# A change to a kernel

A Trainium2 kernel in Tile for eight cores. Each change is traced through the code before it is run; then its result is given, and at the end why.

## The inputs

From the reference program:

~~~python
D_MODEL = 1024
BATCH = 1
SEQ = 256
DEPTH = 1
HEAD_DIM = 64
N_HEADS_NA = 8
N_HEADS_DIL = 8
D_NA = N_HEADS_NA * HEAD_DIM
D_DIL = N_HEADS_DIL * HEAD_DIM
D_MIX = D_NA + D_DIL
GRID_W = 64
NA_ROWS_MAX = 8
NA_COLS = 16
DIL_CONFIGS = ((128, 1), (512, 4), (2048, 16))
Q_BLOCK = 128
PEER_HEADS = 8
PEER_NKEYS = 128
PEER_N = PEER_NKEYS * PEER_NKEYS
PEER_DKEY = 256
PEER_TOPK = 16
PEER_TOKEN_BLOCK = 128
EPS = 1e-6
kernel_name = "hybrid_na_dilated_peer_block"
_drawn_inputs = setup_float32
def setup_float32(seed: int = 0) -> dict:
    key = jax.random.key(0)
    ks = jax.random.split(key, 16)
    f32 = jnp.float32
    L, D = DEPTH, D_MODEL
    def nrm(k, shape, std):
        return jax.random.normal(k, shape, f32) * std
    return {
        "x": nrm(ks[0], (BATCH, SEQ, D), 1.0),
        "c": nrm(ks[1], (BATCH, D), 1.0),
        "ada_w": nrm(ks[2], (L, D, 6 * D), 0.5 * D ** -0.5),
        "ada_b": nrm(ks[3], (L, 6 * D), 0.01),
        "norm1_g": 1.0 + nrm(ks[4], (L, D), 0.02),
        "w_in": nrm(ks[5], (L, D, 3 * D_MIX), D ** -0.5),
        "na_rpb": nrm(ks[6], (L, N_HEADS_NA, 2 * NA_ROWS_MAX - 1, 2 * NA_COLS - 1), 0.1),
        "out_norm_na_g": 1.0 + nrm(ks[7], (L, D_NA), 0.02),
        "out_norm_dil_g": 1.0 + nrm(ks[8], (L, D_DIL), 0.02),
        "w_out": nrm(ks[9], (L, D_MIX, D), D_MIX ** -0.5),
        "norm2_g": 1.0 + nrm(ks[10], (L, D), 0.02),
        "peer_wq": nrm(ks[11], (L, D, PEER_HEADS * PEER_DKEY), D ** -0.5),
        "peer_subkeys": nrm(ks[12], (L, 2, PEER_NKEYS, PEER_DKEY // 2), (PEER_DKEY // 2) ** -0.5),
        "peer_u": nrm(ks[13], (L, PEER_N, D), D ** -0.5),
        "peer_v": nrm(ks[14], (L, PEER_N, D), 1.0),
        "final_g": 1.0 + nrm(ks[15], (D,), 0.02),
    }
def setup_float32(seed=0):
    import zlib
    import numpy as np
    out = dict(_drawn_inputs(seed))
    spreads = {}
    factors = {'norm1_g': 4.169,
     'na_rpb': 2.865,
     'out_norm_na_g': 69.623,
     'out_norm_dil_g': 71.765,
     'final_g': 23.04,
     'norm2_g': 17.964}
    for name, (base, spread) in spreads.items():
        noise = np.random.default_rng([zlib.crc32(name.encode()), seed]).standard_normal(out[name].shape)
        drawn = base * np.exp(spread * noise) if base else spread * noise
        out[name] = __import__('jax').numpy.asarray(drawn.astype(out[name].dtype))
    for name, factor in factors.items():
        out[name] = (out[name] * factor).astype(out[name].dtype)
    return out
def setup_inputs():
    return {k: jnp.asarray(v).astype(jnp.bfloat16) for k, v in setup_float32(0).items()}
~~~

## The kernel

This version passes the check below. Parts that the changes do not touch are left out, as marked.

~~~python
from contextlib import ExitStack
import numpy as np
import ml_dtypes
import concourse.bass as bass
import concourse.tile as tile
from concourse import mybir
F32 = mybir.dt.float32
F16 = mybir.dt.float16
BF16 = mybir.dt.bfloat16
I32 = mybir.dt.int32
U16 = mybir.dt.uint16
AF = mybir.ActivationFunctionType
OP = mybir.AluOpType
AX = mybir.AxisListType
GROUPS = [list(range(8))]
NEG = -1.0e30
EPS = 1e-6
def input_shard_spec():
    eight = ("core_a", "core_b", "hbm")
    return {
        "c": (None, eight),
        "ada_w": (None, eight, None),
        "na_rpb": (None, eight, None, None),
        "peer_wq": (None, None, eight),
    }
def _bias_table():
    bf = ml_dtypes.bfloat16
    pos = np.arange(256)
    dist = np.abs(pos[:, None] - pos[None, :])
    mult = (dist <= 64) * 1.0 + (dist % 4 == 0) + (dist % 16 == 0)
# ... lines 31 to 34 left out
    hi = dil.astype(bf)
    lo = np.where(dil > -1e29, dil - hi.astype(np.float32), 0.0).astype(bf)
# ... lines 37 to 42 left out
def kernel(tc, ins, outs):
# ... lines 44 to 46 left out
    pid = nc.partition_id()
    v, s, g, pe, sy = nc.vector, nc.scalar, nc.gpsimd, nc.tensor, nc.sync
    ET = mybir.EngineType
    def after(inst, dep, why="bulk load behind an exchange"):
        tc.add_manual_dep(inst.ins, dep.ins.name,
                          mybir.DependencyInfo(mybir.DependencyClass.Sync, mybir.DependencyReason.DATA), reason=why)
        return inst
    with ExitStack() as st:
        cst = st.enter_context(tc.sbuf_pool(name="cst", bufs=1))
        big = st.enter_context(tc.sbuf_pool(name="big", bufs=1))
        wk = st.enter_context(tc.sbuf_pool(name="wk", bufs=1))
        rot = st.enter_context(tc.sbuf_pool(name="rot", bufs=2))
        upl = st.enter_context(tc.sbuf_pool(name="upl", bufs=5))
        pst = st.enter_context(tc.psum_pool(name="pst", bufs=2))
        psm = st.enter_context(tc.psum_pool(name="psm", bufs=2))
        psg = st.enter_context(tc.psum_pool(name="psg", bufs=2))
        st.enter_context(tc.manual_schedule(engines={ET.PE, ET.Activation, ET.DVE, ET.SP}))
        def exchange(dst, src, **pat):
            with tc.collective(replica_groups=GROUPS, shared_outs=[dst], sems=1) as cc:
                (recv,) = cc.sems
                inc = cc.remote_dma_broadcast_einops(dst, src, remote_sem=recv, **pat)
                cc.wait_inc(recv, inc, acquire=[dst])
        def exchanges(items):
            with tc.collective(replica_groups=GROUPS, shared_outs=[i[0] for i in items], sems=len(items)) as cc:
                incs = [cc.remote_dma_broadcast_einops(d, x, remote_sem=sem, **pat)
                        for (d, x, pat), sem in zip(items, cc.sems)]
                for (d, x, pat), sem, inc in zip(items, cc.sems, incs):
                    cc.wait_inc(sem, inc, acquire=[d])
        s.preload_act_table_set("natural_log_exp_and_others")
        ct = cst.tile([128, 1], BF16, name="ct")
        sy.dma_start(out=ct[:], in_=ins["c"].rearrange("o p -> p o"))
        xown = cst.tile([32, 1024], BF16, name="xown")
        sy.dma_start(out=xown[:], in_=ins["x"][0, bass.ds(pid * 32, 32), :])
        adaw = big.tile([128, 6144], BF16, name="adaw", tag="adaw")
        adsrc = ins["ada_w"][0]
        sy.dma_start(out=adaw[:, 0:2048], in_=adsrc[:, 0:2048])
        win = big.tile([128, 8, 6, 64], BF16, name="win", tag="r3")
        wsrc = ins["w_in"].rearrange("o (k p) (c n) -> p (o k) c n", p=128, n=512)
        def load_win(a):
            return [sy.dma_start(out=win[:, :, 2 * a + b, :], in_=wsrc[:, :, 3 * b + a, bass.ds(pid * 64, 64)])
                    for b in range(2)]
        load_win(0)
        dif = cst.tile([128, 128], I32, name="dif")
        g.iota(dif[:], pattern=[[1, 128]], base=0, channel_multiplier=-1)
        sumi = cst.tile([128, 128], I32, name="sumi")
        g.iota(sumi[:], pattern=[[1, 128]], base=0, channel_multiplier=1)
        vrow = cst.tile([80, 128], BF16, name="vrow")
        g.dma_start(out=vrow[0:48, :], in_=ins["ada_b"].rearrange("o (k p) -> (o k) p", p=128))
        g.dma_start(out=vrow[48:56, :], in_=ins["norm1_g"].rearrange("o (k p) -> (o k) p", p=128))
        zero = cst.tile([128, 512], BF16, name="zero")
        v.memset(zero[:], 0.0)
        def warm(n):
            wp = psg.tile([128, 512], F32, name="wp", tag="g")
            for _ in range(n):
                pe.matmul(wp[:], lhsT=zero[:, 0:128], rhs=zero[:], start=True, stop=True)
        warm(5)
        identb = cst.tile([128, 128], BF16, name="identb")
        v.tensor_scalar(out=identb[:], in0=dif[:], scalar1=0, scalar2=None, op0=OP.is_equal)
        ident16 = cst.tile([128, 128], F16, name="ident16")
        v.tensor_copy(out=ident16[:], in_=identb[:])
        ones = cst.tile([128, 128], BF16, name="ones")
        v.memset(ones[:], 1.0 / 1024)
        epst = cst.tile([128, 1], F32, name="epst")
        v.memset(epst[:], EPS)
        g.dma_start(out=vrow[56:64, :], in_=ins["norm2_g"].rearrange("o (k p) -> (o k) p", p=128))
        g.dma_start(out=vrow[64:72, :], in_=ins["final_g"].rearrange("(k p) -> k p", p=128))
        g.dma_start(out=vrow[72:80, 0:64], in_=ins["out_norm_na_g"].rearrange("o (k p) -> (o k) p", p=64))
        g.dma_start(out=vrow[72:80, 64:128], in_=ins["out_norm_dil_g"].rearrange("o (k p) -> (o k) p", p=64))
        iota7 = cst.tile([128, 128], I32, name="iota7")
        g.iota(iota7[:], pattern=[[1, 128]], base=0, channel_multiplier=0)
        code = cst.tile([128, 78], I32, name="code")
        g.iota(code[:, 0:32], pattern=[[1, 32]], base=0, channel_multiplier=0)
        g.iota(code[:, 32:42], pattern=[[16, 2], [1, 5]], base=32, channel_multiplier=0)
        g.iota(code[:, 42:78], pattern=[[16, 12], [1, 3]], base=64, channel_multiplier=0)
        iotaA = cst.tile([128, 16, 16], F16, name="iotaA")
        g.iota(iotaA[:], pattern=[[1, 16], [0, 16]], base=0, channel_multiplier=0,
               allow_small_or_imprecise_dtypes=True)
        sg = cst.tile([128, 1], F32, name="sg")
# ... lines 125 to 128 left out
        sc16 = cst.tile([128, 1], F16, name="sc16")
        v.tensor_tensor(out=sc16[:], in0=sg[:], in1=ct[:], op=OP.mult)
        def rpow(dst, ss):
            t = rot.tile(list(ss.shape), F32, name="lnt")
            s.activation(out=t[:], in_=ss, func=AF.Ln, bias=epst[0:ss.shape[0], :])
            s.activation(out=dst, in_=t[:], func=AF.Exp, scale=-0.5)
        def over_t(ap, n=8):
            return ap.unsqueeze(2).broadcast_to([128, n, 32])
        def over_k(ap, n=8):
            return ap.unsqueeze(1).broadcast_to([128, n, 32])
        def colsum(ps, src, weights, ks):
            sq = rot.tile([128, len(ks), 32], BF16, name="sq")
            s.activation(out=sq[:], in_=src, func=AF.Square)
            for i, k in enumerate(ks):
                pe.matmul(ps[:], lhsT=weights[:], rhs=sq[:, i, :], start=(k == 0), stop=(k == 7))
        xoT = pst.tile([128, 8, 32], BF16, name="xoT", tag="t")
        for k in range(8):
            pe.transpose(xoT[:, k, :], xown[:, 128 * k:128 * k + 128], identb[0:32, 0:32])
        xTs = wk.tile([128, 8, 32], F32, name="xTs")
        cs1 = psm.tile([128, 32], F32, name="cs1", tag="m")
        colsum(cs1, xoT[:], ones, range(8))
        v.tensor_copy(out=xTs[:], in_=xoT[:])
        r0 = wk.tile([128, 32], F32, name="r0")
        rpow(r0[:], cs1[:])
        xnT = wk.tile([128, 8, 32], F16, name="xnT")
        v.tensor_tensor(out=xnT[:], in0=xTs[:], in1=over_k(r0[:]), op=OP.mult)
        xall = big.tile([128, 8, 8, 32], F16, name="xall", tag="r1")
        x_exchange = (xall[:].rearrange("p r c t -> p r (c t)"), xnT[:].rearrange("p c t -> p (c t)"),
                      dict(repeat="R p f -> S p R f"))
        v.tensor_scalar(out=sumi[:], in0=sumi[:], scalar1=127, scalar2=None, op0=OP.bitwise_and)
        flip = cst.tile([128, 128], BF16, name="flip")
        v.tensor_scalar(out=flip[:], in0=sumi[:], scalar1=63, scalar2=None, op0=OP.is_equal)
        blk = cst.tile([128, 128], BF16, name="blk")
        v.memset(blk[:], 0.0)
        v.memset(blk[0:64, 0:64], 1.0 / 512)
        v.memset(blk[64:128, 64:128], 1.0 / 512)
        vps = pst.tile([128, 80], BF16, name="vps", tag="t")
        pe.transpose(vps[:], vrow[:], identb[0:80, 0:80])
        vec = cst.tile([128, 80], F32, name="vec")
        def modulate(lo, n):
            ps = psm.tile([128, n], F32, name="mps", tag="m")
            for f in range(n):
                fc = 128 * (lo + f)
                pe.matmul(ps[:, f:f + 1], lhsT=adaw[:, fc:fc + 128], rhs=sc16[:], start=True, stop=True)
            mine = wk.tile([128, n], F32, name="mymod%d" % lo)
            got = v.tensor_copy(out=mine[:], in_=ps[:])
            parts = wk.tile([128, 8, n], F32, name="mod8_%d" % lo)
            return got, parts, (parts[:], mine[:], dict(repeat="R p f -> S p R f"))
        def mod_sum(dst, parts, lo, n):
            v.tensor_reduce(out=dst, in_=parts[:].rearrange("p r f -> p f r"), axis=AX.X, op=OP.add)
            return v.tensor_tensor(out=dst, in0=dst, in1=vec[:, lo:lo + n], op=OP.add)
        got_my, parts1, m_exchange = modulate(0, 16)
        exchanges([x_exchange, m_exchange])
        v.tensor_copy(out=vec[:], in_=vps[:])
        warm(8)
        iotaT = cst.tile([128, 128, 16], F16, name="iotaT")
        g.iota(iotaT[:], pattern=[[1, 128], [0, 16]], base=0, channel_multiplier=0,
               allow_small_or_imprecise_dtypes=True)
        rpb = cst.tile([128, 6, 64], BF16, name="rpb")
        rh = ins["na_rpb"].rearrange("a b c d -> (a b c d)")
        first = load_win(1)
        after(first[0], got_my)
        for half in range(2):
            src = bass.AP(rh.tensor, (5 - half) * 31 - 48, [[1, 64], [31, 6], [1, 64]])
            sy.dma_start(out=rpb[64 * half:64 * half + 64, :, :], in_=src)
        bias = big.tile([128, 1088], U16, name="bias", tag="bias")
        sy.dma_start(out=bias[:], in_=tbias[bass.ds(pid * 128, 128), :])
# ... lines 196 to 199 left out
        subk = cst.tile([128, 2, 128], BF16, name="subk")
        sy.dma_start(out=subk[:], in_=ins["peer_subkeys"].rearrange("o q n d -> n (o q) d"))
        sy.dma_start(out=adaw[:, 2048:5120], in_=adsrc[:, 2048:5120])
        wout = big.tile([128, 8, 1024], BF16, name="wout", tag="wout")
        wo = ins["w_out"].rearrange("o (h k p) n -> h p (o k) n", h=2, p=64)
        def load_wout(j):
            return [sy.dma_start(out=wout[64 * h:64 * h + 64, :, 256 * j:256 * j + 256],
                                 in_=wo[h][:, :, 256 * j:256 * j + 256]) for h in range(2)]
        for j in range(3):
            load_wout(j)
        modA = cst.tile([128, 16], F32, name="modA")
        mod_sum(modA[:], parts1, 0, 16)
        A1 = cst.tile([128, 8], F32, name="A1")
        v.scalar_tensor_tensor(out=A1[:], in0=modA[:, 8:16], scalar=1.0, in1=vec[:, 48:56], op0=OP.add, op1=OP.mult)
        hT = big.tile([128, 8, 256], F16, name="hT", tag="r2")
        for k in range(8):
            o = hT[:, k, :].rearrange("p (r t) -> p r t", t=32)
            if k % 3 != 1:
                v.tensor_scalar(out=o, in0=xall[:, :, k, :], scalar1=A1[:, k:k + 1],
                                scalar2=modA[:, k:k + 1], op0=OP.mult, op1=OP.add)
            else:
                s.activation(out=o, in_=xall[:, :, k, :], func=AF.Identity,
                             scale=A1[:, k:k + 1], bias=modA[:, k:k + 1])
        rpbm = cst.tile([128, 6, 64], BF16, name="rpbm")
        v.tensor_tensor(out=rpbm[:], in0=rpb[:], in1=namask.unsqueeze(1).broadcast_to([128, 6, 64]), op=OP.add)
        sps = [[(psm if h == 0 else psg).tile([128, 256], F32, name="sp%d%d" % (h, b), tag="s" if h == 0 else "g")
                for b in range(2)] for h in range(2)]
        pps = [psm.tile([128, 256], F32, name="pp%d" % j, tag="m") for j in range(2)]
        qk = [wk.tile([128, 256], F16, name="qk%d" % j) for j in range(2)]
        vv = wk.tile([128, 2, 128], F16, name="vv")
        oT = wk.tile([128, 256], F16, name="oT")
        def project(j):
            for k in range(8):
                pe.matmul(pps[j][:], lhsT=win[:, k, 2 * j:2 * j + 2, :].rearrange("p a b -> p (a b)"), rhs=hT[:, k, :],
                          start=(k == 0), stop=(k == 7))
            if j == 0:
                s.activation(out=qk[0][:], in_=pps[0][:], func=AF.Copy, scale=0.125)
            else:
                v.tensor_copy(out=qk[1][:], in_=pps[1][:])
        v_evac = [pst.tile([128, 128], F32, name="ppv", tag="t") for _ in range(2)]
        def project_v(b):
            for k in range(8):
                pe.matmul(v_evac[b][:], lhsT=hT[:, k, 128 * b:128 * b + 128],
                          rhs=win[:, k, 4:6, :].rearrange("p a b -> p (a b)"), start=(k == 0), stop=(k == 7))
# ... lines 244 to 248 left out
        for b in range(2):
            pe.matmul(sps[1][b][:], lhsT=identb[:], rhs=bhi[:, b, :], start=True, stop=False)
            pe.matmul(sps[1][b][:], lhsT=identb[:], rhs=blo[:, b, :], start=False, stop=False)
        for h in range(2):
            for b in range(2):
                pe.matmul(sps[h][b][:], lhsT=qk[0][64 * h:64 * h + 64, 128 * b:128 * b + 128],
                          rhs=qk[1][64 * h:64 * h + 64, :], start=False, stop=True)
        for b in range(2):
            project_v(b)
        _, parts2, m2_exchange = modulate(16, 24)
        ps_, sms = {}, {}
        for h in range(2):
            for b in range(2):
                mx = wk.tile([128, 1], F32, name="mx%d%d" % (h, b))
                v.tensor_reduce(out=mx[:], in_=sps[h][b][:], axis=AX.X, op=OP.max, negate=True)
                p = wk.tile([128, 256], F16, name="p%d%d" % (h, b))
                sm = wk.tile([128, 1], F32, name="sm%d%d" % (h, b))
                s.activation(out=p[:], in_=sps[h][b][:], func=AF.Exp, bias=mx[:], accum_out=sm[:])
                ps_[h, b], sms[h, b] = p, sm
        ops = psm.tile([128, 256], F32, name="ops", tag="m")
        for h in range(2):
            ptp = pst.tile([128, 2, 256], F16, name="ptp", tag="t")
            for b in range(2):
                p, sm = ps_[h, b], sms[h, b]
                v.reciprocal(out=sm[:], in_=sm[:])
                v.tensor_scalar(out=p[:], in0=p[:], scalar1=sm[:], scalar2=None, op0=OP.mult)
                if h == 0:
                    v.tensor_copy(out=vv[:, b, :], in_=v_evac[b][:])
                for kb in range(2):
                    pe.transpose(ptp[:, kb, 128 * b:128 * b + 128], p[:, 128 * kb:128 * kb + 128], ident16[:])
            pT = wk.tile([128, 2, 256], F16, name="pT%d" % h)
            if h == 0:
                s.activation(out=pT[:], in_=ptp[:], func=AF.Copy)
            else:
                v.tensor_copy(out=pT[:, 0, :], in_=ptp[:, 0, :])
                s.activation(out=pT[:, 1, :], in_=ptp[:, 1, :], func=AF.Copy)
            for kb in range(2):
                pe.matmul(ops[64 * h:64 * h + 64, :], lhsT=vv[:, kb, 64 * h:64 * h + 64], rhs=pT[:, kb, :],
                          start=(kb == 0), stop=(kb == 1))
        got_o = v.tensor_copy(out=oT[:], in_=ops[:])
        cat = wk.tile([128, 8, 32], F16, name="cat")
        exchanges([m2_exchange, (cat[:], oT[:], dict(rearrange="R p (S t) -> S p R t"))])
        for d in load_wout(3)[:1]:
            after(d, got_o)
        wq = big.tile([128, 8, 256], BF16, name="wq", tag="wq")
        sy.dma_start(out=wq[:], in_=ins["peer_wq"].rearrange("o (k p) n -> p (o k) n", p=128))
        Uq = [upl.tile([128, 4, 1024], BF16, name="uq") for _ in range(4)]
        us = ins["peer_u"].rearrange("o (a b) d -> a (o b) d", a=128)
        vs = ins["peer_v"].rearrange("o (a b) d -> a (o b) d", a=128)
        bulk = []
        def load_rows(dst, src, il, dep=None):
            d = sy.dma_start(out=dst[:, il % 4, :], in_=src[:, pid * 16 + il, :] if False else src[:, bass.ds(pid * 16 + il, 1), :])
            if dep is not None:
                after(d, dep)
            if len(bulk) >= 3:
                after(d, bulk[-3], "paced bulk load")
            bulk.append(d)
        for il in range(3):
            load_rows(Uq[il // 4], us, il)
        catg = wk.tile([128, 8, 32], F16, name="catg")
        v.tensor_tensor(out=catg[:], in0=cat[:], in1=over_t(vec[:, 72:80]), op=OP.mult)
        cs2 = psg.tile([128, 32], F32, name="cs2", tag="g")
        colsum(cs2, cat[:], blk, range(8))
        modB = cst.tile([128, 24], F32, name="modB")
        mod_sum(modB[:], parts2, 16, 24)
        G1, SH2, SC2 = modB[:, 0:8], modB[:, 8:16], modB[:, 16:24]
        A2 = cst.tile([128, 8], F32, name="A2")
        v.scalar_tensor_tensor(out=A2[:], in0=SC2, scalar=1.0, in1=vec[:, 56:64], op0=OP.add, op1=OP.mult)
        SH2b = cst.tile([128, 8, 32], F16, name="SH2b")
        v.tensor_copy(out=SH2b[:], in_=over_t(SH2))
        r1 = wk.tile([128, 32], F16, name="r1")
        rpow(r1[:], cs2[:])
        catn = wk.tile([128, 8, 32], F16, name="catn")
        v.tensor_tensor(out=catn[:], in0=catg[:], in1=over_k(r1[:]), op=OP.mult)
        xnew = wk.tile([128, 8, 32], F32, name="xnew")
        h2a = wk.tile([128, 8, 32], F16, name="h2a")
        cs3 = psg.tile([128, 32], F32, name="cs3", tag="g")
        yps = [psm.tile([128, 4, 32], F32, name="yps%d" % j, tag="s") for j in range(2)]
# ... lines 327 to 337 left out
        r2 = wk.tile([128, 32], F16, name="r2")
        rpow(r2[:], cs3[:])
        v.tensor_tensor(out=h2a[:], in0=h2a[:], in1=over_k(r2[:]), op=OP.mult)
        h2o = wk.tile([128, 8, 32], F16, name="h2o")
        got_h = v.tensor_tensor(out=h2o[:], in0=h2a[:], in1=SH2b[:], op=OP.add)
        h2T = wk.tile([128, 8, 256], F16, name="h2T")
# ... lines 344 to 346 left out
        for il in range(3, 16):
            load_rows(Uq[il // 4], us, il, got_h if il == 3 else None)
        Vq = []
        def load_v(i):
            t = upl.tile([128, 4, 1024], BF16, name="uq")
            for il in range(4 * i, 4 * i + 4):
                load_rows(t, vs, il)
            Vq.append(t)
        UT = big.tile([128, 16, 8, 128], BF16, name="UT")
        gl = big.tile([128, 16, 256], F16, name="gl")
        done_t = [0]
        def u_transposes(ev, upto):
            while done_t[0] < upto:
                il = done_t[0]
                done_t[0] += 1
                for hf in range(2):
                    ut = pst.tile([128, 4, 128], BF16, name="ut", tag="t")
                    for c in range(4):
                        cc_ = 4 * hf + c
                        pe.transpose(ut[:, c, :], Uq[il // 4][:, il % 4, 128 * cc_:128 * cc_ + 128], identb[:])
                    if ev[hf] == "v":
                        v.tensor_copy(out=UT[:, il, 4 * hf:4 * hf + 4, :], in_=ut[:])
                    else:
                        s.activation(out=UT[:, il, 4 * hf:4 * hf + 4, :], in_=ut[:], func=AF.Copy)
                if il % 4 == 3 and il // 4 < 3:
                    load_v(il // 4 + 1)
        def a_block(il):
            ap_ = psm.tile([128, 256], F32, name="ap", tag="m")
            for c in range(8):
                pe.matmul(ap_[:], lhsT=UT[:, il, c, :], rhs=h2v[:, c], start=(c == 0), stop=(c == 7))
            s.activation(out=gl[:, il, :], in_=ap_[:], func=AF.Gelu)
        load_v(0)
        skT = cst.tile([128, 2, 128], BF16, name="skT")
        skp = pst.tile([128, 2, 128], BF16, name="skp", tag="t")
# ... lines 381 to 384 left out
        qT = wk.tile([128, 2, 256], F16, name="qT")
        for q in range(2):
            pp = psm.tile([128, 256], F32, name="pq", tag="m")
# ... lines 388 to 391 left out
            if q == 0:
                s.activation(out=o, in_=i, func=AF.Copy)
            else:
                v.tensor_copy(out=o, in_=i)
        scp = psm.tile([128, 2, 2, 128], F32, name="scp", tag="s")
        for q in range(2):
            for b in range(2):
                pe.matmul(scp[:, q, b, :], lhsT=qT[:, q, 128 * b:128 * b + 128], rhs=skT[:, q, :], start=True, stop=True)
        def route():
            scs = wk.tile([128, 4, 128], I32, name="scs")
            v.scalar_tensor_tensor(out=scs[:], in0=scp[:].rearrange("p q b n -> p (q b) n").bitcast(I32), scalar=-128,
                                   in1=iota7[:].unsqueeze(1).broadcast_to([128, 4, 128]),
                                   op0=OP.bitwise_and, op1=OP.bitwise_or)
            top = wk.tile([128, 2, 2, 16], F32, name="top")
            topf = top[:].rearrange("p q b a -> p (q b) a")
            x0 = scs[:].bitcast(F32)
            x1 = wk.tile([128, 4, 128], F32, name="x1")
# ... lines 409 to 414 left out
            tix = wk.tile([128, 4, 16], I32, name="tix")
            v.tensor_scalar(out=tix[:], in0=topf.bitcast(I32), scalar1=127, scalar2=None, op0=OP.bitwise_and)
            tixb = wk.tile([128, 4, 16, 16], F16, name="tixb")
            s.activation(out=tixb[:], in_=tix[:].unsqueeze(3).broadcast_to([128, 4, 16, 16]), func=AF.Copy)
            cand = wk.tile([128, 2, 78], F32, name="cand")
            for (o, a0, na, nb) in ((0, 0, 2, 16), (32, 2, 2, 5), (42, 4, 12, 3)):
                v.tensor_tensor(out=cand[:, :, o:o + na * nb].rearrange("p b (x y) -> p b x y", y=nb),
                                in0=top[:, 0, :, a0:a0 + na].unsqueeze(3).broadcast_to([128, 2, na, nb]),
                                in1=top[:, 1, :, 0:nb].unsqueeze(2).broadcast_to([128, 2, na, nb]), op=OP.add)
            ci = cand[:].bitcast(I32)
            v.scalar_tensor_tensor(out=ci, in0=ci, scalar=-256, in1=code[:].unsqueeze(1).broadcast_to([128, 2, 78]),
                                   op0=OP.bitwise_and, op1=OP.bitwise_or)
            best = wk.tile([128, 2, 16], F32, name="best")
            c1 = wk.tile([128, 2, 78], F32, name="c1")
# ... lines 429 to 431 left out
                v.match_replace(out=c1[:, b], in_to_replace=best[:, b, 0:8], in_values=cand[:, b], imm_value=-3.0e38)
            for b in range(2):
                v.max(out=best[:, b, 8:16], in_=c1[:, b])
            ge = wk.tile([128, 2, 16], F32, name="ge")
            v.tensor_tensor(out=ge[:], in0=best[:], in1=best[:, :, 0:1].broadcast_to([128, 2, 16]), op=OP.subtract)
            s.activation(out=ge[:], in_=ge[:], func=AF.Tanh, scale=0.5)
            pa = wk.tile([128, 2, 2, 16], I32, name="pa")
            bi = best[:].bitcast(I32)
            v.tensor_scalar(out=pa[:, 0], in0=bi, scalar1=4, scalar2=15, op0=OP.logical_shift_right,
                            op1=OP.bitwise_and)
            v.tensor_scalar(out=pa[:, 1], in0=bi, scalar1=15, scalar2=None, op0=OP.bitwise_and)
            paf = wk.tile([128, 4, 16], F16, name="paf")
            v.tensor_copy(out=paf[:], in_=pa[:].rearrange("p q b j -> p (q b) j"))
            gd = wk.tile([128, 2, 16], F32, name="gd")
            v.tensor_scalar(out=gd[:], in0=ge[:], scalar1=-1.0, scalar2=1.0, op0=OP.mult, op1=OP.add)
            eq = wk.tile([128, 4, 16, 16], F16, name="eq")
            v.tensor_tensor(out=eq[:], in0=paf[:].unsqueeze(2).broadcast_to([128, 4, 16, 16]),
                            in1=iotaA[:].unsqueeze(1).broadcast_to([128, 4, 16, 16]), op=OP.is_equal)
            v.reciprocal(out=gd[:], in_=gd[:])
            v.tensor_tensor(out=eq[:], in0=eq[:], in1=tixb[:], op=OP.mult)
            v.scalar_tensor_tensor(out=ge[:], in0=ge[:], scalar=1.0, in1=gd[:], op0=OP.add, op1=OP.mult)
            v.tensor_tensor(out=eq[:, :, 0:8], in0=eq[:, :, 0:8], in1=eq[:, :, 8:16], op=OP.add)
            gz = wk.tile([128, 2], F32, name="gz")
            v.tensor_reduce(out=gz[:], in_=ge[:], axis=AX.X, op=OP.add)
# ... lines 456 to 458 left out
            pk = wk.tile([128, 2, 3, 16], F16, name="pk")
# ... lines 460 to 464 left out
        def send_route(pk):
            pkp = pst.tile([48, 256], F16, name="pkp", tag="t")
            for b in range(2):
                pe.transpose(pkp[:, 128 * b:128 * b + 128], pk[:, b].rearrange("p a b -> p (a b)"), ident16[:])
            pks = wk.tile([48, 8, 2, 16], F16, name="pks")
            v.tensor_copy(out=pks[:], in_=pkp[:].rearrange("p (b s t) -> p s b t", b=2, s=8))
            rt = wk.tile([128, 3, 32], F16, name="rt")
            exchange(rt[:], pks[:].rearrange("p s b t -> p (s b t)"),
                     rearrange="R (k j) (S t) -> S (R j) k t", sizes=dict(k=3))
            return [rt[:, :, 16 * b:16 * b + 16] for b in range(2)]
        ohs = big.tile([128, 2, 2, 128, 16], F16, name="ohs", tag="wout")
        def one_hots(b, rt):
            idx = [rt[:, k, :].unsqueeze(1).broadcast_to([128, 128, 16]) for k in range(3)]
            v.tensor_tensor(out=ohs[:, b, 0], in0=idx[0], in1=iotaT[:], op=OP.is_equal)
            lo = rot.tile([128, 16], F16, name="lo")
            loi = rot.tile([128, 16], I32, name="loi")
            v.tensor_copy(out=loi[:], in_=rt[:, 1, :])
            v.tensor_scalar(out=loi[:], in0=loi[:], scalar1=15, scalar2=None, op0=OP.bitwise_and)
            v.tensor_copy(out=lo[:], in_=loi[:])
            hi = rot.tile([128, 16], F16, name="hi")
            v.tensor_tensor(out=hi[:], in0=rt[:, 1, :], in1=lo[:], op=OP.subtract)
            eh = rot.tile([128, 8, 16], F16, name="eh")
            v.tensor_tensor(out=eh[:], in0=hi[:].unsqueeze(1).broadcast_to([128, 8, 16]),
                            in1=iotaT[:, 0:128:16, :], op=OP.is_equal)
            v.tensor_tensor(out=eh[:], in0=eh[:], in1=rt[:, 2, :].unsqueeze(1).broadcast_to([128, 8, 16]), op=OP.mult)
            el = rot.tile([128, 16, 16], F16, name="el")
            v.tensor_tensor(out=el[:], in0=lo[:].unsqueeze(1).broadcast_to([128, 16, 16]), in1=iotaA[:], op=OP.is_equal)
            v.tensor_tensor(out=ohs[:, b, 1].rearrange("p (h l) t -> p h l t", l=16),
                            in0=eh[:].unsqueeze(2).broadcast_to([128, 8, 16, 16]),
                            in1=el[:].unsqueeze(1).broadcast_to([128, 8, 16, 16]), op=OP.mult)
        def gate_matrix(b, ev):
            gs = big.tile([128, 128, 16], F16, name="gs%d" % b, tag="r%d" % b)
            for tq in range(4):
                gp = psg.tile([128, 4, 128], F32, name="gp", tag="g")
                for tl in range(4):
                    t = 4 * tq + tl
                    pe.matmul(gp[:, tl, :], lhsT=ohs[:, b, 0, :, t], rhs=ohs[:, b, 1, :, t], start=True, stop=True)
                o, i = gs[:, :, 4 * tq:4 * tq + 4], gp[:].rearrange("p t x -> p x t")
                if ev[tq] == "v":
                    v.tensor_copy(out=o, in_=i)
                else:
                    s.activation(out=o, in_=i, func=AF.Copy)
            gr = big.tile([128, 8, 16, 16], F16, name="gr%d" % b, tag="r%d" % (2 + b))
            exchange(gr[:].rearrange("p r i t -> p r (i t)"), gs[:].rearrange("p x t -> p (x t)"),
                     rearrange="R p (S f) -> S p R f")
            return gr
        W = big.tile([128, 16, 256], F16, name="W")
        Wv = W[:].rearrange("p i (r h t) -> p i r h t", h=2, t=16)
        glv = gl[:].rearrange("p i (r h t) -> p i r h t", h=2, t=16)
        def weigh(iq, b, gr):
            sl = slice(4 * iq, 4 * iq + 4)
            v.tensor_tensor(out=Wv[:, sl, :, b, :], in0=gr[:, :, sl, :].rearrange("p r i t -> p i r t"),
                            in1=glv[:, sl, :, b, :], op=OP.mult)
        pk = route()
        for il in range(5):
            a_block(il)
            u_transposes("ss", il + 4)
        rts = send_route(pk)
        one_hots(0, rts[0])
        a_block(5)
        u_transposes("ss", 9)
        a_block(6)
        u_transposes("ss", 10)
        a_block(7)
        one_hots(1, rts[1])
        gr0 = gate_matrix(0, "ssss")
        u_transposes("ss", 11)
        a_block(8)
        u_transposes("ss", 12)
        a_block(9)
        gr1 = gate_matrix(1, "svsv")
        u_transposes("sv", 13)
        for iq in range(2):
            weigh(iq, 0, gr0)
# ... lines 539 to 554 left out
        sy.dma_start(out=adaw[:, 5120:6144], in_=adsrc[:, 5120:6144])
        _, parts3, m3_exchange = modulate(40, 8)
        exchanges([m3_exchange])
        G2 = cst.tile([128, 8], F32, name="G2")
        xf = wk.tile([128, 8, 32], F32, name="xf")
        xg = wk.tile([128, 8, 32], BF16, name="xg")
        cs4 = psg.tile([32, 1], F32, name="cs4", tag="g")
        fp = pst.tile([32, 1024], BF16, name="fp", tag="t")
        pieces = ((0, 4), (4, 6), (6, 8))
        reds = []
        def finish(ph):
# ... lines 566 to 570 left out
            sq = rot.tile([128, n, 32], BF16, name="sqf")
# ... lines 572 to 577 left out
        for ph, (c0, c1) in enumerate(pieces):
            n = c1 - c0
            ypart = wk.tile([128, 8, n, 32], BF16, name="ypart%d" % ph)
            for c in range(c0, c1):
                yp = psm.tile([128, 256], F32, name="yp", tag="m")
# ... lines 583 to 592 left out
            yred = wk.tile([128, 32 * n], BF16, name="yred%d" % ph)
# ... lines 594 to 603 left out
        r3 = wk.tile([32, 1], F32, name="r3")
        rpow(r3[:], cs4[:])
        halves = []
        for hf in range(2):
            sl = slice(512 * hf, 512 * hf + 512)
            fo = wk.tile([32, 512], BF16, name="fo%d" % hf)
# ... lines 610 to 613 left out
            fall = big.tile([32, 8, 512], BF16, name="fall%d" % hf, tag=("adaw", "wout")[hf])
            halves.append((fall[:], fo[:], dict(repeat="R p f -> S p R f")))
        exchanges(halves)
        for hf in range(2):
# ... lines 618 to 620 left out
~~~

## The check

Each version is built for the chip and then run in the instruction-level simulator with its race detector on. The run must end, and the outputs must be finite and agree with the reference within bounds. A version can fail by a data race, a semaphore race, a deadlock, NaN or inf, wrong values, a read of memory that it has not written, or a refusal by the build. The simulator fills memory that was never written with NaN and refuses most reads of bytes that still belong to an earlier tile. Tile gives a tile its slot at its first write; tiles of one tag take their slots in the order in which the code first writes them, while other ready work may be reordered; a deadlock over slots is found when the kernel is built. The race detector takes semaphore waits and drains, with what follows from them, as order. Queue order serves between TensorE's matmuls and transposes, except in the row-tile case below; on another engine it does not order a compute instruction's write after an earlier compute instruction's read, whatever the distance. It also counts as data races, when nothing orders them, two engines on one PSUM bank and 32-partition quadrant, reads included; two matmuls from different row tiles of one tiling mode into one bank and quadrant; and two Pool instructions in which different Q7 cores both read or both write the same 16 partitions, the cores being counted from each operand's start partition. A wait on an engine's compute instruction covers its earlier compute instructions. Most reads of SBUF or PSUM bytes last written under another tensor's name are refused, padding included.

## Change 1, to the kernel above

~~~diff
--- before.py
+++ after.py
@@ -18,6 +18,7 @@
 def input_shard_spec():
     eight = ("core_a", "core_b", "hbm")
     return {
+        "x": (None, eight, None),
         "c": (None, eight),
         "ada_w": (None, eight, None),
         "na_rpb": (None, eight, None, None),
@@ -72,11 +73,14 @@
                         for (d, x, pat), sem in zip(items, cc.sems)]
                 for (d, x, pat), sem, inc in zip(items, cc.sems, incs):
                     cc.wait_inc(sem, inc, acquire=[d])
-        s.preload_act_table_set("natural_log_exp_and_others")
         ct = cst.tile([128, 1], BF16, name="ct")
         sy.dma_start(out=ct[:], in_=ins["c"].rearrange("o p -> p o"))
+        vrow = cst.tile([56, 128], BF16, name="vrow")
+        s.dma_start(out=vrow[0:48, :], in_=ins["ada_b"].rearrange("o (k p) -> (o k) p", p=128))
+        s.dma_start(out=vrow[48:56, :], in_=ins["norm1_g"].rearrange("o (k p) -> (o k) p", p=128))
+        s.preload_act_table_set("natural_log_exp_and_others")
         xown = cst.tile([32, 1024], BF16, name="xown")
-        sy.dma_start(out=xown[:], in_=ins["x"][0, bass.ds(pid * 32, 32), :])
+        sy.dma_start(out=xown[:], in_=ins["x"][0])
         adaw = big.tile([128, 6144], BF16, name="adaw", tag="adaw")
         adsrc = ins["ada_w"][0]
         sy.dma_start(out=adaw[:, 0:2048], in_=adsrc[:, 0:2048])
@@ -90,16 +94,13 @@
         g.iota(dif[:], pattern=[[1, 128]], base=0, channel_multiplier=-1)
         sumi = cst.tile([128, 128], I32, name="sumi")
         g.iota(sumi[:], pattern=[[1, 128]], base=0, channel_multiplier=1)
-        vrow = cst.tile([80, 128], BF16, name="vrow")
-        g.dma_start(out=vrow[0:48, :], in_=ins["ada_b"].rearrange("o (k p) -> (o k) p", p=128))
-        g.dma_start(out=vrow[48:56, :], in_=ins["norm1_g"].rearrange("o (k p) -> (o k) p", p=128))
         zero = cst.tile([128, 512], BF16, name="zero")
         v.memset(zero[:], 0.0)
         def warm(n):
             wp = psg.tile([128, 512], F32, name="wp", tag="g")
             for _ in range(n):
                 pe.matmul(wp[:], lhsT=zero[:, 0:128], rhs=zero[:], start=True, stop=True)
-        warm(5)
+        warm(4)
         identb = cst.tile([128, 128], BF16, name="identb")
         v.tensor_scalar(out=identb[:], in0=dif[:], scalar1=0, scalar2=None, op0=OP.is_equal)
         ident16 = cst.tile([128, 128], F16, name="ident16")
@@ -108,10 +109,11 @@
         v.memset(ones[:], 1.0 / 1024)
         epst = cst.tile([128, 1], F32, name="epst")
         v.memset(epst[:], EPS)
-        g.dma_start(out=vrow[56:64, :], in_=ins["norm2_g"].rearrange("o (k p) -> (o k) p", p=128))
-        g.dma_start(out=vrow[64:72, :], in_=ins["final_g"].rearrange("(k p) -> k p", p=128))
-        g.dma_start(out=vrow[72:80, 0:64], in_=ins["out_norm_na_g"].rearrange("o (k p) -> (o k) p", p=64))
-        g.dma_start(out=vrow[72:80, 64:128], in_=ins["out_norm_dil_g"].rearrange("o (k p) -> (o k) p", p=64))
+        vrowB = cst.tile([24, 128], BF16, name="vrowB")
+        g.dma_start(out=vrowB[0:8, :], in_=ins["norm2_g"].rearrange("o (k p) -> (o k) p", p=128))
+        g.dma_start(out=vrowB[8:16, :], in_=ins["final_g"].rearrange("(k p) -> k p", p=128))
+        g.dma_start(out=vrowB[16:24, 0:64], in_=ins["out_norm_na_g"].rearrange("o (k p) -> (o k) p", p=64))
+        g.dma_start(out=vrowB[16:24, 64:128], in_=ins["out_norm_dil_g"].rearrange("o (k p) -> (o k) p", p=64))
         iota7 = cst.tile([128, 128], I32, name="iota7")
         g.iota(iota7[:], pattern=[[1, 128]], base=0, channel_multiplier=0)
         code = cst.tile([128, 78], I32, name="code")
@@ -162,16 +164,13 @@
         v.memset(blk[:], 0.0)
         v.memset(blk[0:64, 0:64], 1.0 / 512)
         v.memset(blk[64:128, 64:128], 1.0 / 512)
-        vps = pst.tile([128, 80], BF16, name="vps", tag="t")
-        pe.transpose(vps[:], vrow[:], identb[0:80, 0:80])
-        vec = cst.tile([128, 80], F32, name="vec")
-        def modulate(lo, n):
+        def modulate(lo, n, act=False):
             ps = psm.tile([128, n], F32, name="mps", tag="m")
             for f in range(n):
                 fc = 128 * (lo + f)
                 pe.matmul(ps[:, f:f + 1], lhsT=adaw[:, fc:fc + 128], rhs=sc16[:], start=True, stop=True)
             mine = wk.tile([128, n], F32, name="mymod%d" % lo)
-            got = v.tensor_copy(out=mine[:], in_=ps[:])
+            got = s.activation(out=mine[:], in_=ps[:], func=AF.Copy) if act else v.tensor_copy(out=mine[:], in_=ps[:])
             parts = wk.tile([128, 8, n], F32, name="mod8_%d" % lo)
             return got, parts, (parts[:], mine[:], dict(repeat="R p f -> S p R f"))
         def mod_sum(dst, parts, lo, n):
@@ -179,11 +178,11 @@
             return v.tensor_tensor(out=dst, in0=dst, in1=vec[:, lo:lo + n], op=OP.add)
         got_my, parts1, m_exchange = modulate(0, 16)
         exchanges([x_exchange, m_exchange])
-        v.tensor_copy(out=vec[:], in_=vps[:])
-        warm(8)
-        iotaT = cst.tile([128, 128, 16], F16, name="iotaT")
-        g.iota(iotaT[:], pattern=[[1, 128], [0, 16]], base=0, channel_multiplier=0,
-               allow_small_or_imprecise_dtypes=True)
+        vec = cst.tile([128, 80], F32, name="vec")
+        vps = pst.tile([128, 56], BF16, name="vps", tag="t")
+        pe.transpose(vps[:], vrow[:], identb[0:56, 0:56])
+        v.tensor_copy(out=vec[:, 0:56], in_=vps[:])
+        warm(4)
         rpb = cst.tile([128, 6, 64], BF16, name="rpb")
         rh = ins["na_rpb"].rearrange("a b c d -> (a b c d)")
         first = load_win(1)
@@ -214,12 +213,18 @@
         hT = big.tile([128, 8, 256], F16, name="hT", tag="r2")
         for k in range(8):
             o = hT[:, k, :].rearrange("p (r t) -> p r t", t=32)
-            if k % 3 != 1:
-                v.tensor_scalar(out=o, in0=xall[:, :, k, :], scalar1=A1[:, k:k + 1],
-                                scalar2=modA[:, k:k + 1], op0=OP.mult, op1=OP.add)
+            if k in (0, 1, 3, 4, 6, 7):
+                hT_inst = (g if k == 7 else v).tensor_scalar(out=o, in0=xall[:, :, k, :], scalar1=A1[:, k:k + 1],
+                                                   scalar2=modA[:, k:k + 1], op0=OP.mult, op1=OP.add)
             else:
                 s.activation(out=o, in_=xall[:, :, k, :], func=AF.Identity,
                              scale=A1[:, k:k + 1], bias=modA[:, k:k + 1])
+        iotaT = cst.tile([128, 128, 16], F16, name="iotaT")
+        iota_inst = g.iota(iotaT[:], pattern=[[1, 128], [0, 16]], base=0, channel_multiplier=0,
+               allow_small_or_imprecise_dtypes=True)
+        tc.add_manual_dep(iota_inst.ins, hT_inst.ins.name,
+                          mybir.DependencyInfo(mybir.DependencyClass.NoSync, mybir.DependencyReason.DATA),
+                          reason="not ahead of the exchanges")
         rpbm = cst.tile([128, 6, 64], BF16, name="rpbm")
         v.tensor_tensor(out=rpbm[:], in0=rpb[:], in1=namask.unsqueeze(1).broadcast_to([128, 6, 64]), op=OP.add)
         sps = [[(psm if h == 0 else psg).tile([128, 256], F32, name="sp%d%d" % (h, b), tag="s" if h == 0 else "g")
@@ -255,7 +260,6 @@
                           rhs=qk[1][64 * h:64 * h + 64, :], start=False, stop=True)
         for b in range(2):
             project_v(b)
-        _, parts2, m2_exchange = modulate(16, 24)
         ps_, sms = {}, {}
         for h in range(2):
             for b in range(2):
@@ -265,27 +269,32 @@
                 sm = wk.tile([128, 1], F32, name="sm%d%d" % (h, b))
                 s.activation(out=p[:], in_=sps[h][b][:], func=AF.Exp, bias=mx[:], accum_out=sm[:])
                 ps_[h, b], sms[h, b] = p, sm
-        ops = psm.tile([128, 256], F32, name="ops", tag="m")
+        for b in range(2):
+            v.tensor_copy(out=vv[:, b, :], in_=v_evac[b][:])
+        ptps = []
         for h in range(2):
             ptp = pst.tile([128, 2, 256], F16, name="ptp", tag="t")
+            ptps.append(ptp)
             for b in range(2):
                 p, sm = ps_[h, b], sms[h, b]
                 v.reciprocal(out=sm[:], in_=sm[:])
                 v.tensor_scalar(out=p[:], in0=p[:], scalar1=sm[:], scalar2=None, op0=OP.mult)
-                if h == 0:
-                    v.tensor_copy(out=vv[:, b, :], in_=v_evac[b][:])
                 for kb in range(2):
                     pe.transpose(ptp[:, kb, 128 * b:128 * b + 128], p[:, 128 * kb:128 * kb + 128], ident16[:])
-            pT = wk.tile([128, 2, 256], F16, name="pT%d" % h)
-            if h == 0:
-                s.activation(out=pT[:], in_=ptp[:], func=AF.Copy)
-            else:
-                v.tensor_copy(out=pT[:, 0, :], in_=ptp[:, 0, :])
-                s.activation(out=pT[:, 1, :], in_=ptp[:, 1, :], func=AF.Copy)
+        pTs = [wk.tile([128, 2, 256], F16, name="pT%d" % h) for h in range(2)]
+        s.activation(out=pTs[0][:], in_=ptps[0][:], func=AF.Copy)
+        v.tensor_copy(out=pTs[1][:, 0, :], in_=ptps[1][:, 0, :])
+        s.activation(out=pTs[1][:, 1, :], in_=ptps[1][:, 1, :], func=AF.Copy)
+        ops = psm.tile([128, 256], F32, name="ops", tag="s")
+        _, parts2, m2_exchange = modulate(16, 24, True)
+        vpsB = psm.tile([128, 24], BF16, name="vpsB", tag="m")
+        pe.transpose(vpsB[:], vrowB[:], identb[0:24, 0:24])
+        for h in range(2):
             for kb in range(2):
-                pe.matmul(ops[64 * h:64 * h + 64, :], lhsT=vv[:, kb, 64 * h:64 * h + 64], rhs=pT[:, kb, :],
+                pe.matmul(ops[64 * h:64 * h + 64, :], lhsT=vv[:, kb, 64 * h:64 * h + 64], rhs=pTs[h][:, kb, :],
                           start=(kb == 0), stop=(kb == 1))
         got_o = v.tensor_copy(out=oT[:], in_=ops[:])
+        v.tensor_copy(out=vec[:, 56:80], in_=vpsB[:])
         cat = wk.tile([128, 8, 32], F16, name="cat")
         exchanges([m2_exchange, (cat[:], oT[:], dict(rearrange="R p (S t) -> S p R t"))])
         for d in load_wout(3)[:1]:
@@ -397,6 +406,7 @@
         for q in range(2):
             for b in range(2):
                 pe.matmul(scp[:, q, b, :], lhsT=qT[:, q, 128 * b:128 * b + 128], rhs=skT[:, q, :], start=True, stop=True)
+        ge = wk.tile([128, 2, 16], F32, name="ge")
         def route():
             scs = wk.tile([128, 4, 128], I32, name="scs")
             v.scalar_tensor_tensor(out=scs[:], in0=scp[:].rearrange("p q b n -> p (q b) n").bitcast(I32), scalar=-128,
@@ -415,7 +425,7 @@
             tix = wk.tile([128, 4, 16], I32, name="tix")
             v.tensor_scalar(out=tix[:], in0=topf.bitcast(I32), scalar1=127, scalar2=None, op0=OP.bitwise_and)
             tixb = wk.tile([128, 4, 16, 16], F16, name="tixb")
-            s.activation(out=tixb[:], in_=tix[:].unsqueeze(3).broadcast_to([128, 4, 16, 16]), func=AF.Copy)
+            g.tensor_copy(out=tixb[:], in_=tix[:].unsqueeze(3).broadcast_to([128, 4, 16, 16]))
             cand = wk.tile([128, 2, 78], F32, name="cand")
             for (o, a0, na, nb) in ((0, 0, 2, 16), (32, 2, 2, 5), (42, 4, 12, 3)):
                 v.tensor_tensor(out=cand[:, :, o:o + na * nb].rearrange("p b (x y) -> p b x y", y=nb),
@@ -432,9 +442,7 @@
                 v.match_replace(out=c1[:, b], in_to_replace=best[:, b, 0:8], in_values=cand[:, b], imm_value=-3.0e38)
             for b in range(2):
                 v.max(out=best[:, b, 8:16], in_=c1[:, b])
-            ge = wk.tile([128, 2, 16], F32, name="ge")
             v.tensor_tensor(out=ge[:], in0=best[:], in1=best[:, :, 0:1].broadcast_to([128, 2, 16]), op=OP.subtract)
-            s.activation(out=ge[:], in_=ge[:], func=AF.Tanh, scale=0.5)
             pa = wk.tile([128, 2, 2, 16], I32, name="pa")
             bi = best[:].bitcast(I32)
             v.tensor_scalar(out=pa[:, 0], in0=bi, scalar1=4, scalar2=15, op0=OP.logical_shift_right,
@@ -443,6 +451,8 @@
             paf = wk.tile([128, 4, 16], F16, name="paf")
             v.tensor_copy(out=paf[:], in_=pa[:].rearrange("p q b j -> p (q b) j"))
             gd = wk.tile([128, 2, 16], F32, name="gd")
+            return paf, gd, tixb
+        def route2(paf, gd, tixb):
             v.tensor_scalar(out=gd[:], in0=ge[:], scalar1=-1.0, scalar2=1.0, op0=OP.mult, op1=OP.add)
             eq = wk.tile([128, 4, 16, 16], F16, name="eq")
             v.tensor_tensor(out=eq[:], in0=paf[:].unsqueeze(2).broadcast_to([128, 4, 16, 16]),
@@ -471,27 +481,32 @@
             rt = wk.tile([128, 3, 32], F16, name="rt")
             exchange(rt[:], pks[:].rearrange("p s b t -> p (s b t)"),
                      rearrange="R (k j) (S t) -> S (R j) k t", sizes=dict(k=3))
-            return [rt[:, :, 16 * b:16 * b + 16] for b in range(2)]
+            return rt
         ohs = big.tile([128, 2, 2, 128, 16], F16, name="ohs", tag="wout")
+        eh = wk.tile([128, 8, 32], F16, name="eh")
+        el = wk.tile([128, 16, 32], F16, name="el")
         def one_hots(b, rt):
-            idx = [rt[:, k, :].unsqueeze(1).broadcast_to([128, 128, 16]) for k in range(3)]
-            v.tensor_tensor(out=ohs[:, b, 0], in0=idx[0], in1=iotaT[:], op=OP.is_equal)
-            lo = rot.tile([128, 16], F16, name="lo")
-            loi = rot.tile([128, 16], I32, name="loi")
-            v.tensor_copy(out=loi[:], in_=rt[:, 1, :])
-            v.tensor_scalar(out=loi[:], in0=loi[:], scalar1=15, scalar2=None, op0=OP.bitwise_and)
-            v.tensor_copy(out=lo[:], in_=loi[:])
-            hi = rot.tile([128, 16], F16, name="hi")
-            v.tensor_tensor(out=hi[:], in0=rt[:, 1, :], in1=lo[:], op=OP.subtract)
-            eh = rot.tile([128, 8, 16], F16, name="eh")
-            v.tensor_tensor(out=eh[:], in0=hi[:].unsqueeze(1).broadcast_to([128, 8, 16]),
-                            in1=iotaT[:, 0:128:16, :], op=OP.is_equal)
-            v.tensor_tensor(out=eh[:], in0=eh[:], in1=rt[:, 2, :].unsqueeze(1).broadcast_to([128, 8, 16]), op=OP.mult)
-            el = rot.tile([128, 16, 16], F16, name="el")
-            v.tensor_tensor(out=el[:], in0=lo[:].unsqueeze(1).broadcast_to([128, 16, 16]), in1=iotaA[:], op=OP.is_equal)
+            v.tensor_tensor(out=ohs[:, b, 0], in0=rt[:, 0, 16 * b:16 * b + 16].unsqueeze(1).broadcast_to([128, 128, 16]),
+                            in1=iotaT[:], op=OP.is_equal)
+            if b == 0:
+                loi = wk.tile([128, 32], I32, name="loi")
+                v.tensor_copy(out=loi[:], in_=rt[:, 1, :])
+                v.tensor_scalar(out=loi[:], in0=loi[:], scalar1=15, scalar2=None, op0=OP.bitwise_and)
+                lo = wk.tile([128, 32], F16, name="lo")
+                v.tensor_copy(out=lo[:], in_=loi[:])
+                hi = wk.tile([128, 32], F16, name="hi")
+                v.tensor_tensor(out=hi[:], in0=rt[:, 1, :], in1=lo[:], op=OP.subtract)
+                for hf in range(2):
+                    sl = slice(16 * hf, 16 * hf + 16)
+                    v.tensor_tensor(out=el[:, :, sl], in0=lo[:, sl].unsqueeze(1).broadcast_to([128, 16, 16]),
+                                    in1=iotaA[:], op=OP.is_equal)
+                    v.tensor_tensor(out=eh[:, :, sl], in0=hi[:, sl].unsqueeze(1).broadcast_to([128, 8, 16]),
+                                    in1=iotaT[:, 0:128:16, :], op=OP.is_equal)
+                v.tensor_tensor(out=eh[:], in0=eh[:], in1=rt[:, 2, :].unsqueeze(1).broadcast_to([128, 8, 32]), op=OP.mult)
+            sl = slice(16 * b, 16 * b + 16)
             v.tensor_tensor(out=ohs[:, b, 1].rearrange("p (h l) t -> p h l t", l=16),
-                            in0=eh[:].unsqueeze(2).broadcast_to([128, 8, 16, 16]),
-                            in1=el[:].unsqueeze(1).broadcast_to([128, 8, 16, 16]), op=OP.mult)
+                            in0=eh[:, :, sl].unsqueeze(2).broadcast_to([128, 8, 16, 16]),
+                            in1=el[:, :, sl].unsqueeze(1).broadcast_to([128, 8, 16, 16]), op=OP.mult)
         def gate_matrix(b, ev):
             gs = big.tile([128, 128, 16], F16, name="gs%d" % b, tag="r%d" % b)
             for tq in range(4):
@@ -515,18 +530,22 @@
             sl = slice(4 * iq, 4 * iq + 4)
             v.tensor_tensor(out=Wv[:, sl, :, b, :], in0=gr[:, :, sl, :].rearrange("p r i t -> p i r t"),
                             in1=glv[:, sl, :, b, :], op=OP.mult)
-        pk = route()
-        for il in range(5):
+        parts_r = route()
+        for il in range(4):
             a_block(il)
             u_transposes("ss", il + 4)
+        s.activation(out=ge[:], in_=ge[:], func=AF.Tanh, scale=0.5)
+        pk = route2(*parts_r)
+        a_block(4)
+        u_transposes("ss", 8)
         rts = send_route(pk)
-        one_hots(0, rts[0])
         a_block(5)
         u_transposes("ss", 9)
+        one_hots(0, rts)
         a_block(6)
         u_transposes("ss", 10)
         a_block(7)
-        one_hots(1, rts[1])
+        one_hots(1, rts)
         gr0 = gate_matrix(0, "ssss")
         u_transposes("ss", 11)
         a_block(8)
~~~

### Trace

**Step 1. Inventory.**
- Spec: `x` is sharded on axis 1; `xown` reads `ins["x"][0]`.
- Head: `vrow` shrinks to 56 rows and loads from ACT's queue. The table preload follows it. `warm(5)` becomes `warm(4)`.
- New `vrowB` [24,128] holds the last four gains.
- `modulate` gains `act`. `vps` [128,56] (pst "t") moves after the first exchanges, and `vec` is filled in two parts. `warm(8)` becomes `warm(4)`.
- `hT`: k=7 goes to Pool, k=2 and 5 to ACT, the rest to DVE. `iotaT` moves behind k=7.
- Attention: `vv` copies are hoisted, `modulate(16, 24, True)` moves later, `ops` moves from "m" to "s", and `vpsB` is new in "m".
- Routing: `ge` is outside, `route` is split, tanh moves, and `tixb` goes to Pool.
- One-hots: `eh`, `el`, `lo`, `hi`, `loi` cover 32 tokens, in `wk`.
- Main sequence: the calls are re-interleaved.

**Step 2. x shard.** x is [1,256,1024], so a core's shard is [1,32,1024] and `[0]` gives [32,1024], the shape of `xown`. Does shard number equal `pid`? `na_rpb` is sharded with the same `eight` tuple on heads, and its core's `w_in` slice is `bass.ds(pid * 64, 64)`. A mismatch there would pair the wrong head with the bias, so the passing code fixes shard = pid. No other printed line reads `ins["x"]`.

**Step 3. vrow and vrowB.** Rows 0:48 are `ada_b` (6144/128 = 48) and 48:56 are `norm1_g`, so all 56 are written. In `vrowB`, 0:8, 8:16 and both halves of 16:24 are written, so all 24 are full. The transpose [24,128] against `identb[0:24, 0:24]` gives [128,24]. Column j goes to `vec[:, 56+j]`: norm2 at 56:64, final at 64:72, out norms at 72:80, the old numbering. A 2-byte transpose writes pairs into words (the Trainium skill, PSUM page); 56 and 24 are even and start at column 0, so every element lands in place.

**Step 4. Readers of vec.** Is anything in 56:80 read before its late copy? `mod_sum` 0:16 and A1 (48:56) use the first part. `catg` (72:80) and `A2` (56:64) come after `v.tensor_copy(out=vec[:, 56:80], in_=vpsB[:])` in DVE's order. `finish` is partly left out, but it is called much later. No early read is printed.

**Step 5. PSUM slots.** Two slots each for t, m, s and g make eight banks.
- t: xoT 0, vps 1, v_evac 0 and 1, ptp 0 and 1. ptp0 needs v_evac[0] released by its `vv` copy. That copy now precedes the reciprocals on DVE and waits only for `project_v(0)`, which is earlier on PE. No cycle.
- m: cs1 0, mps 1, pps 0 and 1, mps(16) 0, vpsB 1. mps(16) waits for the qk[0] evacuation and vpsB for the qk[1] one, both earlier. The next "m" tile is pq or whatever unseen lines hold, the same parity as before.
- s: sps00 0, sps01 1, ops 0. ops waits for the max and exp of sps00; ACT and DVE have both ahead of the work that ops needs. yps then takes 1 and 0; the latter waits for `got_o`, before the exchange it depends on.

**Step 6. Engine order around ops.** PE: 8 transposes, 24 modulate matmuls, the vpsB transpose, 4 ops matmuls. ACT: four exps, pT0, half of pT1, then `mine`. DVE: maxes, `vv`, normalisation, pT1's other half, oT, vec. Every wait points backwards in these lists. Can ACT reading mps meet a writer? vpsB is in the other bank, so no. The pT1 halves read one bank from DVE and ACT; Tile orders same-bank pairs within a tensor. The ops halves are different column tiles, partitions 0:64 and 64:128, both with K = 128.

**Step 7. hT on Pool.** At k=7 the operands are SBUF: `xall[:, :, 7, :]` [128,8,32] F16 and two fp32 [128,1] scalars. There is no PSUM, which Pool could not access. All start at partition 0, so each Q7 core keeps its own partitions. `hT_inst` ends the loop bound to something: k=7 is in the tuple, so it is the Pool instruction. The NoSync edge to `iotaT` is therefore same-engine and points backwards. iotaT's writes do not touch hT. PE's `project` reads of `hT[:, 7]` receive a tracked wait.

**Step 8. iotaT readers.** Only `one_hots` reads it, far later, across engines, so the dependency tracker supplies the wait. Values up to 127 are exact in F16.

**Step 9. route split.** `route` writes `ge` without rebinding it, and `route2` also uses only `ge[:]`, so the closure works. `route2` receives paf, gd and tixb; eq and gz are local. Lines 456-458 and 460-464 are left out; if they named a `route` local they would fail, but no printed line shows one. `pa` and `bi` are consumed inside `route`. Tanh on ACT follows block 3 and UT 7, and waits for DVE's subtract. Does DVE in `route` wait for ACT work behind tanh? `tixb` no longer comes from ACT, and the "ss" evacuations are not DVE's. No cycle.

**Step 10. tixb on Pool.** I32 in, F16 out, both [128,4,16,16] with the last input step 0, in SBUF; values ≤127 are exact. The DVE multiply in `route2` reads it behind a tracked wait. The send_route exchange needs pk, hence tixb, so Pool has a forward order.

**Step 11. Block order.** Blocks 0..3 with UT up to 7, then block 4 with `u_transposes("ss", 8)`: the same counts as the old loop. load_v(1) still fires at il = 3 under the unseen or first calls, so the upl rotation is unchanged.

**Step 12. one_hots.** With b=0: loi = rt1 & 15, lo, hi = rt1 − lo over 32 tokens. hf=0 fills columns 0:16 of el and eh, hf=1 fills 16:32; all are written before the [128,8,32] gate multiply. Then b=0 reads 0:16 and b=1 reads 16:32. Shapes [128,8,16,16] match, eh with steps 32,0,1 and el with 0,32,1. Token t=20 has b=1, column 4, so the index is `rt[:, 0, 20]`, as before. `lo` and `hi` are used only under b == 0. Calls pass `rts` whole, and both b values are called in order.

**Step 13. Space.** wk gains 512+1024+128+64+64 = 1792 B; rot loses two sets of 256+512+32+64+32, also 1792 B. vrowB adds 256 B. The growth is small.

**Step 14. Weighing.** No fault was found. The riskiest new access is PE's read of Pool-written `hT[:, 7]` together with the moved slot for `ops`; Tile's tracked wait on the `hT` tile closes the first, and the releases of sps00, earlier on ACT and DVE, close the second. What remains is the hidden lines of `route2`. The forecast is a pass.

Verdict before the run: it passes the check (chance of passing: 87 in 100).

### Result

The version passed the check.

## Why change 1 passed

A near version deadlocked:

~~~text
concourse.bass_interp.DeadlockException: Deadlock detected!
Tile sp01_289 (needed by I-319, InstMatmult from kernel.py::252) is waiting for a slot of tag 's' of pool 'psm' (bufs=2); all of that tag's slots are held by sp00_288, vps_243.
If the tiles on a line above must be live at the same time, raise bufs= for their tag or give some of them another tag.
Core 0, ins I-320, InstMatmult from kernel.py::255 deadlocked waiting for instruction I-319, InstMatmult from kernel.py::252 to start in instruction I-320
Core 0, ins I-321, InstMatmult from kernel.py::256 deadlocked waiting for instruction I-320, InstMatmult from kernel.py::255 to start in instruction I-321
[cut]
~~~

From that version to this one:

~~~diff
--- before.py
+++ after.py
@@ -180,7 +180,7 @@
         exchanges([x_exchange, m_exchange])
         vec = cst.tile([128, 80], F32, name="vec")
-        vps = psm.tile([128, 80], BF16, name="vps", tag="s")
-        pe.transpose(vps[:, 0:56], vrow[:], identb[0:56, 0:56])
-        v.tensor_copy(out=vec[:, 0:56], in_=vps[:, 0:56])
+        vps = pst.tile([128, 56], BF16, name="vps", tag="t")
+        pe.transpose(vps[:], vrow[:], identb[0:56, 0:56])
+        v.tensor_copy(out=vec[:, 0:56], in_=vps[:])
         warm(4)
         rpb = cst.tile([128, 6, 64], BF16, name="rpb")
@@ -288,5 +288,6 @@
         ops = psm.tile([128, 256], F32, name="ops", tag="s")
         _, parts2, m2_exchange = modulate(16, 24, True)
-        pe.transpose(vps[:, 56:80], vrowB[:], identb[0:24, 0:24])
+        vpsB = psm.tile([128, 24], BF16, name="vpsB", tag="m")
+        pe.transpose(vpsB[:], vrowB[:], identb[0:24, 0:24])
         for h in range(2):
             for kb in range(2):
@@ -294,5 +295,5 @@
                           start=(kb == 0), stop=(kb == 1))
         got_o = v.tensor_copy(out=oT[:], in_=ops[:])
-        v.tensor_copy(out=vec[:, 56:80], in_=vps[:, 56:80])
+        v.tensor_copy(out=vec[:, 56:80], in_=vpsB[:])
         cat = wk.tile([128, 8, 32], F16, name="cat")
         exchanges([m2_exchange, (cat[:], oT[:], dict(rearrange="R p (S t) -> S p R t"))])
~~~

The easiest place to break was the lifetime of the gains' PSUM tile across attention. `vec` is now filled in two parts, the second after `modulate(16, 24, True)`.

The near version used one tile for both parts: `vps = psm.tile([128, 80], BF16, name="vps", tag="s")`. Its last write, `pe.transpose(vps[:, 56:80], ...)`, and last read, `v.tensor_copy(out=vec[:, 56:80], in_=vps[:, 56:80])`, stand after the score matmuls. Tag "s" of `psm` has two slots. The message names both holders, `sp00_288` and `vps_243`, while `sp01_289` needs one for I-319. The message also shows I-320 waiting for I-319 to start and I-321 for I-320. PE's instructions keep their written order, so the late transpose of `vps` stays behind the matmul that needs its slot.

In this version `vps` is a [128, 56] tile of `pst` tag "t". Its last reader is `v.tensor_copy(out=vec[:, 0:56], in_=vps[:])`, written before the first `v_evac` matmul. `vpsB` takes tag "m" after `mps`, in the slot of `pps[1]`, whose reader `v.tensor_copy(out=qk[1][:], in_=pps[1][:])` is earlier. Tag "s" then serves `sp00`, `sp01` and `ops`, and `ops` waits only for earlier max and exp reads of `sp00`. The slot limit comes from the code, the deadlock from the message.

On a chip. No chip run of this version is shown, and a pass in the simulator leaves that open.

The trace in hindsight. The forecast was right. Step 5 decided it, with step 6's engine orders: it puts `vps` in "t", `vpsB` in "m" and `ops` in "s". It does not name the copy of `vec[:, 0:56]` that frees the slot which `v_evac[1]` takes.

Step 9 is false in "Tanh on ACT follows block 3 and UT 7": the loop ends with `u_transposes("ss", 7)`, and `while done_t[0] < upto` stops after il = 6, so the last is UT 6. The conclusion stands.

Steps 4, 5, 9 and 11 leaned partly on left-out lines (`finish`, the next "m" tile, the hidden lines that now stand in `route2`, the first U transposes). The simulator pass settles that these raised no fault there.

To carry over. When one PSUM tile is filled in two parts at distant points of a manually scheduled kernel, check whether its last use comes after later tiles of the same tag need the slot, counting against `bufs`.
